# A change to a kernel

A Trainium2 kernel in raw Bass. Each change is traced through the code before it is run; then its result is given, and at the end why.

## The inputs

From the reference program:

~~~python
D_MODEL = 1024
BATCH = 1
SEQ = 256
DEPTH = 2
GRID_W = 64
CTX_LEN = 256
N_EVEN = (DEPTH + 1) // 2
N_ODD = DEPTH // 2
EPS = 1e-6
ROPE_BASE = 10000.0
BLOCK = 128
F_GROUPS = 4
F_GROUP_DIM = 128
F_WIDTH = F_GROUPS * F_GROUP_DIM
MLA_HEADS = 8
MLA_NOPE = 64
MLA_ROPE = 32
MLA_V = 64
MLA_Q_RANK = 384
MLA_KV_RANK = 256
MLA_WIDTH = MLA_HEADS * MLA_V
MLA_SCALE = 1.0 / math.sqrt(MLA_NOPE + MLA_ROPE)
EVEN_SPLITS = (F_WIDTH, F_WIDTH, MLA_Q_RANK, MLA_KV_RANK, MLA_ROPE, MLA_WIDTH)
EVEN_IN = sum(EVEN_SPLITS)
KV_COL0 = 2 * F_WIDTH + MLA_Q_RANK
KV_COL1 = KV_COL0 + MLA_KV_RANK + MLA_ROPE
EVEN_OUT = F_WIDTH + MLA_WIDTH
GQA_HEADS = 16
GQA_KV_HEADS = 4
GQA_GROUP = GQA_HEADS // GQA_KV_HEADS
GQA_HEAD_DIM = 64
WINDOW = 128
GQA_Q = GQA_HEADS * GQA_HEAD_DIM
GQA_KV = GQA_KV_HEADS * GQA_HEAD_DIM
GQA_WIDTH = GQA_Q
GQA_SCALE = 1.0 / math.sqrt(GQA_HEAD_DIM)
ODD_SPLITS = (GQA_Q, GQA_KV, GQA_KV, GQA_WIDTH)
ODD_IN = sum(ODD_SPLITS)
HEAD_DIM = 64
N_BRANCH = 4
def setup_inputs(seed=0):
    out = dict(first_inputs(seed))
    for name, value in second_inputs(seed + 1).items():
        if name != "x":
            out[name + "_2"] = value
    return out
def setup_inputs(seed=0):
    import zlib
    import numpy as np
    out = dict(_drawn_inputs(seed))
    spreads = {}
    factors = {'ctx': 3.235,
     'b_mod': 4.642,
     'norm_g': 8.0,
     'e_q_norm': 8.0,
     'e_w_qb': 4.067,
     'e_kv_norm': 8.0,
     'o_sink': 8.0,
     'b_ada_2': 3.238,
     'pool_scale_2': 24.47,
     'b_up_2': 8.0}
    for name, (base, spread) in spreads.items():
        noise = np.random.default_rng([zlib.crc32(name.encode()), seed]).standard_normal(out[name].shape)
        drawn = base * np.exp(spread * noise) if base else spread * noise
        out[name] = __import__('jax').numpy.asarray(drawn.astype(out[name].dtype))
    for name, factor in factors.items():
        out[name] = (out[name] * factor).astype(out[name].dtype)
    return out
~~~

## The kernel

This version passes the check below. Parts that the changes do not touch are left out, as marked.

~~~python
from contextlib import ExitStack
import concourse.bass as bass
from concourse import mybir
F32 = mybir.dt.float32
F32R = mybir.dt.float32r
I32 = mybir.dt.int32
ALU = mybir.AluOpType
ACT = mybir.ActivationFunctionType
AX_X = mybir.AxisListType.X
P = 128
D = 1024
KD = D // P
N = 256
TC = N // P
TALL = 2 * TC
COLS = 512
# ... lines 17 to 38 left out
R_CB, R_FQ, R_GT, R_UP, R_CW, R_PS, R_N = 0, 6, 10, 42, 74, 80, 82
# ... lines 40 to 48 left out
WSLOTS, WCOLS = 3, 4 * COLS
# ... lines 50 to 78 left out
def first_jobs():
    lo, hi, last = (0, 1, 2, 3), (4, 5, 6, 7), (7,)
    jobs = [(("vec",), last)]
# ... lines 82 to 84 left out
    jobs += [(("xT", k), lo) for k in range(4, KD)] + [(("mod rows", 1, 1), lo)]
# ... lines 86 to 113 left out
    jobs += [(("oxT", n), hi if n < 4 else lo) for n in range(KD)]
# ... lines 115 to 130 left out
def layer_jobs(last=False):
    lo, hi = (0, 1, 2, 3), (4, 5, 6, 7)
    jobs = [(("xT", t, b), hi) for t in range(TC) for b in range(2)] + [(("cols",), (7,))]
# ... lines 134 to 149 left out
        if g == 1:
            jobs += mod_jobs(LAYER_MODS, 0, lo)
    jobs += [(("o", h, t), lo) for h in range(2) for t in range(TC)]
    jobs += mod_jobs(LAYER_MODS, 1, (6,)) + mod_jobs(LAYER_MODS, 2, (7,)) + mod_jobs(LAYER_MODS, 3, lo)
    jobs += [(("x2T", t, b), (4 + 2 * t + b,)) for t in range(TC) for b in range(2)]
# ... lines 155 to 161 stand in the diff
            jobs += mod_jobs(LAYER_MODS, 4, lo) + mod_jobs(LAYER_MODS, 5, lo)
    return jobs
CHUNKS_BESIDE = (2, 2, 2, 2, 2, 2, 2)
def gate_jobs(j, group):
    return [((s, j, i), group) for s in ("gate", "prod") for i in range(2)]
def place_jobs(jobs):
    turn, held, place = {}, [0] * 8, {}
    for name, group in jobs:
        n = turn.get(group, 0)
        turn[group] = n + 1
        bank = group[n % len(group)]
        assert name not in place, name
        place[name] = (bank, held[bank])
        held[bank] += 1
# ... lines 176 to 179 left out
COUNTS = {
# ... lines 181 to 184 left out
    "h_ready": (KD, 0), "h_whole": (KD, 0),
    "max_ready": (3 * MH + GH, 8), "exp_done": (GH, 0), "p_ready": (MH + GH, 8),
    "cols_ready": (0, 1), "angles_ready": (1, 0), "rotary_ready": (1, 0),
    "exponent_ready": (1, 0), "ctanh_done": (1, 0), "rotated": (0, 2), "forget_act": (0, 1), "forget_ready": (0, 1),
    "forget_zero": (2, 0), "masks_ready": (1, 0), "silu_ready": (1, 0), "split_free": (len(FIRST_SPLIT), len(SPLIT_SLABS)),
# ... lines 190 to 196 stand in the diff
        self.layer = layer
        self.last = layer == LAYERS - 1
        self.place = FIRST_PLACE if layer is None else LAST_PLACE if self.last else LAYER_PLACE
        self.mods = FIRST_MODS if layer is None else LAYER_MODS
        self.slabs = FIRST_SLABS if layer is None else LAYER_SLABS
# ... lines 202 to 204 left out
    def at(self, name, n):
        return self.of(*COUNTS[name], n)
    def bank(self, job, n):
        b, i = self.place[job]
        return b, self.of(FIRST_HELD[b], LAYER_HELD[b], i + n)
    def slab(self, name):
        n = self.of(len(FIRST_SLABS), len(LAYER_SLABS), self.slabs.index(name))
        return n % WSLOTS, n // WSLOTS
# ... lines 213 to 226 left out
        self.eng, self.sem, self.n, self.start, self.sec = eng, sem, 0, 0, None
    def section(self, sec, per=0):
        self.sec, self.per = sec, per
        self.start, self.n = self.start + self.n, 0
    def link(self, ins):
        self.n += 1
        ins.then_inc(self.sem, 1)
        self.eng.wait_ge(self.sem, self.sec.of(self.start, self.per, self.n))
def program(nc, t, out):
    ctx = ExitStack()
    with ctx:
        def sb(name, shape, dt=F32, where=ctx):
            return where.enter_context(nc.sbuf_tensor(name, shape, dt))
        def sem(name):
            return ctx.enter_context(nc.semaphore(name))
        bank = [ctx.enter_context(nc.psum_tensor(f"bank{b}", [P, COLS], F32)) for b in range(8)]
# ... lines 243 to 246 left out
        mcol = sb("modulation_columns", [P, 2, 2 * KD])
        mcol2 = sb("modulation_columns_2", [P, 2, KD])
# ... lines 249 to 289 left out
        hhigh_e = sb("even_hT_high", [P, KD, 2 * N], F32R, where=project)
        hlow_e = sb("even_hT_low", [P, KD, 2 * N], F32R, where=project)
# ... lines 292 to 297 left out
        def sums(sec, c, v=0):
# ... lines 299 to 303 left out
        whole_e = C3.rearrange("p (k n) -> p k n", k=KD)
# ... lines 305 to 319 left out
        cpad = bigE[:, P + PE_MODS * D:P + PE_MODS * D + KD * 32].rearrange("p (k n) -> p k n", k=KD)
# ... lines 321 to 330 left out
        hhigh_o = sb("odd_hT_high", [P, KD, 2 * N], F32R, where=odd)
        hlow_o = sb("odd_hT_low", [P, KD, 2 * N], F32R, where=odd)
# ... lines 333 to 335 left out
        oyT = sb("odd_yT", [P, KD, N], where=odd)
# ... lines 337 to 341 left out
        oqT = sb("odd_qT", [P, KD, N], where=odd)
# ... lines 343 to 354 left out
        oflat = xn_o[:, :, :].rearrange("p t n -> p (t n)")
        otanh = oflat[:, 2 * 2 * COLS:3 * 2 * COLS].rearrange("p (b n) -> p b n", b=2)
        otmp = oflat[:, 2 * 2 * COLS:3 * 2 * COLS].rearrange("p (b n) -> p b n", b=2)
        fing = oflat[:, 3 * 2 * COLS:4 * 2 * COLS]
        hyb = ExitStack()
# ... lines 360 to 367 stand in the diff
        lrow = sb("layer_rows", [R_N, P], where=hyb)
        lcol = sb("layer_columns", [P, R_N], where=hyb)
        hcol = sb("halved_gate_bias", [P, 32], where=hyb)
        fbias = sb("forget_bias", [FH, 1], where=hyb)
        wpool = sb("pool_weights", [P, 2, P], where=hyb)
        conv = sb("conv_v", [P, 2, N + LINE // 2], where=hyb)
        pooled = sb("pooledT", [P, 2, N], where=hyb)
        fright = sb("forget_of_keys", [P, FH, N], F32R, where=hyb)
        fleft = sb("forget_of_queries", [P, N], F32R, where=hyb)
# ... lines 377 to 380 left out
        late_high = sb("late_weights_high", [P, WCOLS], F32R, where=late)
        late_low = sb("late_weights_low", [P, WCOLS], F32R, where=late)
        late.close()
        qT = sb("qT", [P, 4, N], where=hyb)
        kT = sb("kT", [P, 4, N], where=hyb)
        vr = sb("v", [P, TC, 8, HD], where=hyb)
        prob = sb("prob", [P, 2, 3 * P], where=hyb)
        probT = sb("probT", [P, 2, 3 * P], where=hyb)
        tanhg = sb("gate_tanh", [P, 2, COLS], where=hyb)
        term = sb("branch_terms", [P, 2, COLS], where=hyb)
        rtmp = sb("rotary_products", [P, 2, 8, 16], where=hyb)
        sb("hidden_filler", [P, 240], where=hyb)
# ... lines 393 to 400 left out
        kH = sb("hybrid_constants", [P, KH_SEL], where=hyb)
        forget = sb("forget", [FH, 4, N], where=hyb)
        hyb.close()
        up_parts = [[v[:, :, :, :].rearrange("p b k n -> p (b k n)") for v in (hhigh, hlow)],
                    [v[:, :] for v in (late_high, late_low)]]
        chh, cc = (term[:, i, :].rearrange("p (m n) -> p m n", m=2) for i in range(2))
        whole = merged
        hdn = merged[:, :, :].rearrange("p (b i) n -> p b i n", b=2)
# ... lines 409 to 430 left out
        S = {name: sem(name) for name in COUNTS}
        def w_slab(name, h, l):
# ... lines 433 to 458 left out
            if name[:2] == "up":
# ... lines 460 to 491 left out
        def _(sp):
# ... lines 493 to 523 left out
            for l in range(LAYERS):
                sec = Section(l)
                for name, h in LAYER_SLABS:
                    if l == 0 and (name, h) == ("in0", 0):
                        load_first_biases()
                    if (name, h) == ("o1", 0):
                        b, n = sec.bank(("PV", 3), 1)
                        sp.wait_ge(free[b], n)
                        for part in range(2):
                            sp.dma_start(up_raw[part].rearrange("p (k n) -> p k n", k=4),
                                         w_slab("up0", part, l)[0]).then_inc(late_in[part], 16)
# ... lines 535 to 542 left out
        def _(pool):
            order = Order(pool, S["pool_order"])
            def mod_start(sec, c):
# ... lines 546 to 548 left out
                w, bias, c0 = mod_source(sec, c)
                for v in range(sec.mods[c][1] if sec.layer is not None or c >= PE_MODS else 0):
                    order.link(pool.memset(sums(sec, c, v), 0.0))
                    pool.dma_start(sums(sec, c, v)[0:1, :], bias[c0:c0 + D].unsqueeze(0)).then_inc(acc_init[b], 16)
# ... lines 553 to 649 left out
        def _(pe):
            sec = Section()
            def start(job):
                b, before = sec.bank(job, 0)
                if sec.layer is not None or before > 0:
                    pe.wait_ge(free[b], before)
                return bank[b]
# ... lines 657 to 662 left out
            def product(*args, **kw):
                return track(pe.matmul(*args, **kw))
            def signal(ins, sem):
                assert ins is last[0]
                if last[1]:
                    owed.append(sem)
# ... lines 669 to 671 left out
            def done(ins, job):
                signal(ins, full[sec.bank(job, 0)[0]])
            def copied(job):
                b, n = sec.bank(job, 1)
                pe.wait_ge(free[b], n)
            def pay_owed(job):
                copied(job)
                o = bank[sec.bank(job, 0)[0]]
                while owed:
                    product(o[:, 0:1], ones, ones[:, 0:1], start=True, stop=True)
# ... lines 682 to 687 left out
            def slab(name, h):
                if name == "up0":
                    pe.wait_ge(S["late_low"], sec.at("late_low", h + 1))
                    return [v.rearrange("p (k n) -> p k n", k=4) for v in up_parts[h]]
                slot, before = sec.slab((name, h))
                if is_in_place(name, h):
                    pe.wait_ge(S["even_low"], EVEN_SPLIT.index((name, h)) + 1)
                    return in_place_view(name, h)
                if is_split(name, h):
                    pe.wait_ge(w_free[slot], before + 1)
                    return split_view(sec, name, h)
                pe.wait_ge(w_full[slot], before * 16 + 16)
                return w_view(sec, name, h)
# ... lines 701 to 703 left out
            def product_of_parts(o, a, b, start, stop, skip_group_check=False):
                product(o, a[0], b[0], start=start, stop=False, skip_group_check=skip_group_check)
                product(o, a[0], b[1], start=False, stop=False, skip_group_check=skip_group_check)
                return product(o, a[1], b[0], start=False, stop=stop, skip_group_check=skip_group_check)
            def multiply(o, a, b, **kw):
                if isinstance(a, list):
                    return product_of_parts(o, a, b, **kw)
                return product(o, a, b, **kw)
            def cut(w, k, c0, n):
                if isinstance(w, list):
                    return [part[:, k, c0:c0 + n] for part in w]
                return w[:, k, c0:c0 + n]
            def used(ins, name, h):
                if is_split(name, h):
                    signal(ins, S["split_free"])
                    return
                if is_in_place(name, h):
                    signal(ins, S["even_free"])
                signal(ins, w_free[sec.slab((name, h))[0]])
            def reduce_part(c, *parts):
# ... lines 724 to 726 left out
                for v in parts or range(streams):
                    if rows:
                        for h in range(2):
                            o = start(("mod", c, v, h))
                            ins = product(o[:, :], ones, sums(sec, c, v)[:, COLS * h:COLS * h + COLS],
                                            start=True, stop=True)
                            done(ins, ("mod", c, v, h))
                    else:
                        o = start(("mod", c)) if v == 0 else bank[sec.bank(("mod", c), 0)[0]]
                        for k in range(KD):
                            ins = product(o[:, v * KD + k:v * KD + k + 1], sums(sec, c, v)[:, P * k:P * k + P],
# ... lines 738 to 742 left out
            def features_out(names, jobs, src, ntok, per, width=P, wait=lambda k: None):
                outs = []
                for h in range(2):
                    w = slab(*names[h])
                    for m in range(len(jobs) * per):
                        if m % per == 0 and h == 0:
                            outs.append(start(jobs[m // per]))
                        o = outs[m // per][0:width, (m % per) * ntok:(m % per + 1) * ntok]
                        for k in range(4):
                            if m == 0:
                                wait(4 * h + k)
                            ins = multiply(o, cut(w, k, m * width, width), src(4 * h + k),
                                            start=(h + k + m % per == 0), stop=(h == 1 and k == 3),
                                            skip_group_check=per > 1)
# ... lines 757 to 762 stand in the diff
                for h in range(nh):
                    between(h)
                    w = slab(*names[h])
                    for i, o in enumerate(outs):
                        for k in range(kn):
                            if i == 0:
                                wait(kn * h + k)
# ... lines 770 to 773 left out
                    used(ins, *names[h])
            def tokens_out_by_tile(names, jobs, src, between=lambda i: None):
                for i, job in enumerate(jobs):
                    o = start(job)
                    for h in range(2):
                        pieces = names[h] in IN_PIECES
                        w = first_piece(*names[h]) if pieces else slab(*names[h])
                        for k in range(4):
                            if pieces and k == 2:
                                slab(*names[h])
# ... lines 784 to 787 left out
                        if i == len(jobs) - 1:
                            used(ins, *names[h])
                    between(i)
            def keep_busy(o, n):
                for _ in range(n):
                    product(o[:, 0:N], ones, kst[:, 0:N], start=True, stop=True)
# ... lines 794 to 807 left out
            def start_rows(*chunks):
                for n in chunks:
# ... lines 810 to 815 left out
                    for k in range(4):
                        ins = product(o[32 * k:32 * k + 32, :], cpad[:, 4 * (q % 2) + k, :], w[:, k, :],
                                      start=(q % 2 == 0), stop=(q % 2 == 1), skip_group_check=True)
# ... lines 819 to 822 left out
            def add_quarters(c, half):
                o = start(("mod", c, half))
                copied(("mod rows", c, half))
                for k in range(4):
                    n0 = COLS * half + P * k
                    ins = product(o[:, 2 * k:2 * k + 2], modrow[:, c, n0:n0 + P], quarters, start=True, stop=True)
# ... lines 829 to 834 left out
            turn_x("xT", xn_e, range(4, KD), TALL)
            def h_e(k):
                return [hhigh_e[:, k, :], hlow_e[:, k, :]]
            def h_e_tokens(k, i):
                return [part[:, k, P * i:P * i + P] for part in (hhigh_e, hlow_e)]
            def h_e_ready(k):
                pe.wait_ge(S["h_ready"], k + 1)
            def both(h):
                return [(h, 0), (h, 1)]
            fin = [start(("fin", m)) for m in range(4)]
            keep_busy(fin[0], 3)
            for half in range(2):
                w = slab("fin", half)
                for k in range(4):
                    h_e_ready(4 * half + k)
                    for m, o in enumerate(fin):
# ... lines 851 to 869 left out
            for g in range(5):
                if g < 4:
                    o = start(("f1", g))
                    for s in range(2):
                        for part in range(2):
                            ch = KE_CH + P * part
                            ins = product(o[:, P * s:P * s + P], fT[:, g, s, P * part + 1:P * part + P + 1],
                                          kE[:, ch:ch + P], start=(part == 0), stop=(part == 1),
                                          skip_group_check=True)
# ... lines 879 to 881 left out
                if g > 0:
                    copied(("f1", g - 1))
                    o = start(("f2", g - 1))
                    for s in range(2):
                        for part in range(2):
                            seq = KE_SEQ + N * part
                            ins = product(o[:, N * s:N * s + N], dft1[:, (g - 1) % 2, s, P * part:P * part + P],
                                          kE[:, seq:seq + N], start=(part == 0), stop=(part == 1),
                                          skip_group_check=True)
# ... lines 891 to 931 left out
            for h in range(MH + 2):
# ... lines 933 to 946 left out
                if h >= 3 and h % 2 == 1:
# ... lines 948 to 960 left out
                    for kb in range(TC):
                        for j in range(2):
                            r, a = HD * j, 2 * g + j
                            ins = product(pv[r:r + HD, N:2 * N], ev[:, TC + kb, NOPE * a:NOPE * a + NOPE],
                                          probT_e[:, j, 2, N * kb:N * kb + N], start=(kb == 0), stop=(kb == 1),
                                          skip_group_check=True)
# ... lines 967 to 981 left out
            tokens_out(both("eout0"), [("eout", 0, i) for i in range(TALL)], eyT_tokens, COLS,
                       wait=lambda k: copied(("PV", k - 4)) if k >= 4 else None)
# ... lines 984 to 996 left out
            def h_split(stream):
                def wait(k):
                    if k % 2 == 0:
                        pe.wait_ge(S["u_ready"], 4 * stream + k // 2 + 1)
                return wait
# ... lines 1002 to 1006 left out
            tokens_out(both("oq0"), [("oq", 0, i) for i in range(TC)], h_tokens, COLS, wait=h_split(0),
                       between=turn_context)
            tokens_out(both("oq1"), [("oq", 1, i) for i in range(TC)], h_tokens, COLS)
            tokens_out(both("okv"), [("okv", i) for i in range(TALL)], h_tokens, COLS, wait=h_split(1))
# ... lines 1011 to 1030 left out
            for g in range(2):
                features_out(both(f"og{g}"), [("og", 2 * g), ("og", 2 * g + 1)],
                             lambda k: [hhigh_o[:, k, 0:N], hlow_o[:, k, 0:N]], N, 2,
                             wait=turn_first if g == 1 else lambda k: None)
# ... lines 1035 to 1037 left out
            def first_pairs(i, o):
                for k in range(4):
                    copied(("OPV", k))
                    ins = multiply(o[:, :], oyT_tokens(k, i), cut(slab("oout0", 0), k, 0, COLS),
                                   start=(k == 0), stop=False)
                if i == TC - 1:
                    used(ins, "oout0", 0)
            for p in range(GPAIRS + 2):
                if p < GPAIRS:
# ... lines 1047 to 1050 left out
                    for (i, j), o in tiles.items():
                        r = HD * j
                        product(o[:, :], oqT[r:r + HD, p, P * i:P * i + P], okT[r:r + HD, g, :],
                                  start=True, stop=True)
                    for j in range(2):
                        for i in range(TC):
                            o, other = tiles[i, j], P * (1 - i)
                            ins = product(o[:, other:other + P], masks[:, 0, :], masks[:, 1 + i, :],
                                            start=False, stop=True, skip_group_check=True)
                            done(ins, ("OS", p, i, j))
                if p >= 2:
# ... lines 1062 to 1067 left out
                    if p == GPAIRS + 1:
                        oout.append(start(("oout", 0, 1)))
# ... lines 1070 to 1073 left out
                    for kb in range(TALL):
                        for j in range(2):
                            r = HD * j
                            ins = product(pv[r:r + HD, 0:N], ov[:, kb, HD * g:HD * g + HD],
# ... lines 1078 to 1101 left out
            w = slab("oout0", 1)
            for i, o in enumerate(oout):
                for k in range(4, KD):
                    if i == 0:
                        copied(("OPV", k))
                    ins = multiply(o[:, :], oyT_tokens(k, i), cut(w, k - 4, 0, COLS), start=False, stop=(k == KD - 1))
                done(ins, ("oout", 0, i))
            used(ins, "oout0", 1)
            tokens_out_by_tile(both("oout1"), [("oout", 1, i) for i in range(TC)], oyT_tokens)
            def columns_of_sums(c, o, ks):
                for k in ks:
                    ins = product(o[:, k:k + 1], sums(sec, c)[:, P * k:P * k + P], ones[:, 0:1], start=True, stop=True)
                return ins
            def columns_and_constants(c, idle, after):
                slot, before = sec.chunk(c, 3)
                pe.wait_ge(m_free[slot], before + 1)
                o = start(("mod", c))
                columns_of_sums(c, o, range(4))
                keep_busy(idle, 1)
                ins = columns_of_sums(c, o, range(4, KD))
                done(ins, ("mod", c))
                signal(ins, S["acc_used"])
                keep_busy(idle, after)
            copied(("OPT", GPAIRS - 1, 1, 1))
            columns_and_constants(7, bank[sec.bank(("OPT", GPAIRS - 1, 1, 1), 0)[0]], 1)
# ... lines 1127 to 1132 stand in the diff
                        if k % 2 == 0:
                            pe.wait_ge(S["u_ready"], sec.at("u_ready", 4 * n + k // 2 + 1))
                    return wait
                def turn_tile(tt, name="xT", n0=0):
                    pe.wait_ge(S["xn_ready"], sec.at("xn_ready", n0 + tt + 1))
# ... lines 1138 to 1142 left out
                def first_tile(o, tt, h, ks=range(4)):
                    w = slab("in2", h)
                    copied(("xT", tt, h))
                    for k in ks:
                        ins = product(o[:, :], whole[:, 4 * h + k, P * tt:P * tt + P], w[:, k, :],
# ... lines 1148 to 1150 left out
                    if tt == TC - 1:
                        used(ins, "in2", h)
# ... lines 1153 to 1165 left out
                def mixed_tile(name, parts, wait=lambda k: None):
                    outs = [start(p[0]) for p in parts]
                    for h in range(2):
                        w = slab(name, h)
                        for (job, c0, n, tok), o in zip(parts, outs):
                            for m in range(2):
                                for k in range(4):
                                    first, final = h + k == 0, h == 1 and k == 3
                                    if m == 0 and c0 == 0:
                                        wait(4 * h + k)
                                    if tok:
                                        ins = multiply(o[:, n * m:n * m + n], ui(4 * h + k, m), cut(w, k, c0, n),
                                                        start=first and m == 0, stop=final, skip_group_check=True)
                                    else:
                                        ins = multiply(o[:, N * m:N * m + N], cut(w, k, c0 + P * m, P),
                                                        u(4 * h + k), start=first and m == 0, stop=final,
                                                        skip_group_check=True)
                            if h == 1:
                                done(ins, job)
                        used(ins, name, h)
# ... lines 1186 to 1190 left out
                for h in range(2):
                    w = slab("forget", h)
# ... lines 1193 to 1197 left out
                    used(ins, "forget", h)
# ... lines 1199 to 1208 left out
                for m in range(2):
                    o = start(("poolT", m))
                    for g in range(2):
                        for i in range(TC):
                            c = HD * (2 * m + g)
                            ins = product(o[HD * g:HD * g + HD, 0:N], pin[:, i, c:c + HD],
                                            poolm[:, i, 2 * m + g, :], start=(i == 0), stop=(i == TC - 1))
                    done(ins, ("poolT", m))
                def mix_pools():
# ... lines 1218 to 1221 left out
                    for m in range(2):
                        ins = product(o[:, N * m:N * m + N], wpool[:, m, :], pooled[:, m, :], start=True, stop=True)
# ... lines 1224 to 1240 left out
                def gate_tile(j):
                    features_out(both(f"gate{j}"), [("gate", j, 0), ("gate", j, 1)], u, N, 2,
                                 wait=lambda k: between_halves(j, k))
# ... lines 1244 to 1260 left out
                for g in range(8):
                    if g < 4:
# ... lines 1263 to 1265 left out
                        tiles = [start(("S", g, j)) for j in range(2)]
                        for i in range(TC):
                            c, n = P * i, P * (i + 1)
                            for j, o in enumerate(tiles):
                                r = HD * j
                                product(o[:, c:c + n], qT[r:r + HD, g, P * i:P * i + P], kT[r:r + HD, g, 0:n],
                                          start=(i == 0), stop=True, skip_group_check=True)
                        if g == 2:
                            pe.wait_ge(S["forget_ready"], sec.at("forget_ready", 1))
                        for j, o in enumerate(tiles):
                            for i in range(TC):
                                c, n = P * i, P * (i + 1)
                                if g >= 2:
                                    f = 2 * (g - 2) + j
                                    product(o[:, c:c + n], fleft[0:FROWS, P * i:P * i + P], fright[0:FROWS, f, 0:n],
                                              start=False, stop=True, skip_group_check=True)
                                ins = product(o[:, c + n - P:c + n], masks[:, 0, :], masks[:, 1, :], start=False,
                                                stop=True, skip_group_check=True)
# ... lines 1284 to 1296 left out
                tokens_out(both("o0"), [("o", 0, i) for i in range(TC)], ui, COLS, wait=u_split(1))
                tokens_out_by_tile(both("o1"), [("o", 1, i) for i in range(TC)], ui)
                def sums_of_second():
# ... lines 1300 to 1304 left out
                    def row(h):
                        ins = product(rows[h][:, :], ones, sums(sec, 3)[:, COLS * h:COLS * h + COLS],
# ... lines 1307 to 1312 left out
                    ins = columns_of_sums(1, o, range(4, KD))
# ... lines 1314 to 1319 left out
                    ins = columns_of_sums(2, o, range(4, KD))
# ... lines 1321 to 1325 left out
                keep_busy(start(("up", 0, 0)), 3)
                def up_of_tile(o, tt, ks):
                    for k in ks:
                        if k == 6:
                            pe.wait_ge(S["late_low"], sec.at("late_low", 3))
                        if k % 4 == 0:
                            pe.wait_ge(S["u_ready"], sec.at("u_ready", 8 + 2 * tt + k // 4 + 1))
                        ins = multiply(o[:, :], ui(k, tt), cut(slab("up0", k // 4), k % 4, 0, COLS),
                                       start=(k == 0), stop=(k == KD - 1))
                    if KD - 1 in ks:
                        done(ins, ("upt", tt))
                def turn_up(outs, tt):
                    copied(("upt", tt))
                    for i, o in enumerate(outs):
# ... lines 1340 to 1342 left out
                        if tt == TC - 1:
                            done(ins, ("up", 0, i))
# ... lines 1345 to 1347 left out
                up_of_tile(o, 0, range(4, KD))
                o = start(("upt", 1))
                up_of_tile(o, 1, range(4))
                firsts_up = [start(("up", 0, i)) for i in range(2)]
                turn_up(firsts_up, 0)
                up_of_tile(o, 1, range(4, KD))
                def finish_first(k):
                    if k == 3:
# ... lines 1356 to 1363 stand in the diff
                        d = j - 1
                        pe.wait_ge(S["hdn_ready"], sec.at("hdn_ready", d + 1))
                        def down_part(w, s, i, h):
                            for k in range(2):
                                if d == 7 and s == 1 and k == 1:
                                    slab("down7", 1)
                                hid = [part[:, d % 2, 2 * s + k, P * i:P * i + P] for part in (hhigh, hlow)]
                                ins = multiply(downs[i, h][:, :], hid, cut(w, k, COLS * h, COLS),
                                                start=(d + s + k == 0), stop=(d == 7 and s + k == 2))
                            return ins
                        if d < 7:
                            for s in range(2):
                                w = slab(f"down{d}", s)
# ... lines 1377 to 1379 left out
                                used(ins, f"down{d}", s)
                        else:
                            if sec.last:
                                copied(("up", 7, 0))
                                keep_busy(bank[sec.bank(("up", 7, 0), 0)[0]], 2)
                            for i in range(TC):
                                for h, s in ((0, 0), (1, 0), (0, 1), (1, 1)):
                                    w = first_piece("down7", 1) if s == 1 else slab("down7", 0)
                                    ins = down_part(w, s, i, h)
                                    if s == 1:
                                        done(ins, ("down", i, h))
                                    if i + h == 2:
                                        used(ins, "down7", s)
                if sec.last:
                    pay_owed(("down", 1, 1))
                else:
                    copied(("up", 7, 1))
                    for c in (4, 5):
                        columns_and_constants(c, bank[sec.bank(("up", 7, 1), 0)[0]], 1)
        @block.scalar
        def _(act):
            sec = Section()
            order = Order(act, S["act_order"])
            order.section(sec)
            def ready(job):
                b, n = sec.bank(job, 1)
                act.wait_ge(full[b], n)
                return bank[b]
            def release(ins, job):
                ins.then_inc(free[sec.bank(job, 0)[0]], 1)
# ... lines 1410 to 1423 left out
            def copied(job):
                b, n = sec.bank(job, 1)
                act.wait_ge(free[b], n)
            def high_part(name, h):
                slot, before = sec.slab((name, h))
# ... lines 1429 to 1440 left out
            def high(*names):
# ... lines 1442 to 1446 left out
            def modulate_stream(v):
                for n in range(4 * v, 4 * v + 4):
# ... lines 1449 to 1451 left out
                    for j in range(2):
                        k = 2 * (n % 4) + j
                        ins = act.activation(whole_o(n)[:, j, :], o[:, N * j:N * j + N], ACT.Identity,
                                             bias=mcol[:, 0, v * KD + k:v * KD + k + 1],
                                             scale=mcol[:, 1, v * KD + k:v * KD + k + 1])
                    release(ins, ("oxT", n))
# ... lines 1458 to 1462 left out
            def gate_rows(c, dst, scale=1.0, parts=(0,)):
                for v in parts:
                    for h in range(2):
                        o = ready(("mod", c, v, h))
                        ins = act.activation(dst[v][:, COLS * h:COLS * h + COLS], o[:, :], ACT.Copy, scale=scale)
                        release(ins, ("mod", c, v, h))
            def copy_out(job, dst, src, scale=1.0):
                release(act.activation(dst, src, ACT.Copy, scale=scale), job)
            def high_e(name, h):
                slot, before = sec.slab((name, h))
# ... lines 1473 to 1504 left out
            act.wait_ge(S["h_ready"], KD)
# ... lines 1506 to 1600 left out
            for p in range(GPAIRS + 1):
                b = p % 2
                for j in range(2):
                    if p < GPAIRS:
# ... lines 1605 to 1612 left out
                        act.activation(esink[:, b, TC * j:TC * j + TC], negmax[:, b, TC * j:TC * j + TC], ACT.Exp,
                                       bias=sink[:, 0, h:h + 1]).then_inc(S["exp_done"], 1)
# ... lines 1615 to 1624 left out
            def load_rows(l):
                act.dma_start(lrow[R_CB:R_FQ, :], rows_of(l, t["b_in_2"], BW, 3 * BW)).then_inc(lrow_in, 16)
                act.dma_start(lrow[R_FQ:R_GT, :], rows_of(l, t["b_in_2"], 7 * BW, 2 * BW)).then_inc(lrow_in, 16)
                act.dma_start(lrow[R_GT:R_UP, :], rows_of(l, t["b_in_2"], GATE0, 4 * D)).then_inc(lrow_in, 16)
                act.dma_start(lrow[R_UP:R_CW, :], rows_of(l, t["b_up_2"], 0, DFF)).then_inc(lrow_in, 16)
# ... lines 1630 to 1671 left out
            for l in range(LAYERS):
                sec = Section(l)
                order.section(sec)
                def modulate_block(name, tt, b, cols):
                    o = ready((name, tt, b))
                    for n in range(4):
                        k = 4 * b + n
                        ins = act.activation(whole[:, k, P * tt:P * tt + P], o[:, P * n:P * n + P], ACT.Identity,
                                             bias=cols[:, 0, k:k + 1], scale=cols[:, 1, k:k + 1])
# ... lines 1681 to 1697 left out
                def add_columns(job, dst, row):
                    o = ready(job)
                    for m in range(2):
                        ins = act.activation(dst[:, m, :], o[:, N * m:N * m + N], ACT.Identity,
                                             bias=lcol[:, row + m:row + m + 1])
                    release(ins, job)
# ... lines 1704 to 1708 left out
                high("in4", "forget")
# ... lines 1710 to 1719 left out
                act.activation(forget[:, 0, :], o[0:FH, 0:N], ACT.Identity, bias=fbias[:, 0:1])
                ins = act.activation(forget[:, 1, :], o[0:FH, 0:N], ACT.Abs, bias=fbias[:, 0:1])
                release(ins, ("forget",))
# ... lines 1723 to 1729 left out
                act.activation(forget[:, 3, :], forget[:, 2, :], ACT.Ln, bias=1.0).then_inc(S["forget_act"], 1)
                def gate_tanh(j):
                    for i in range(2):
# ... lines 1733 to 1737 left out
                        for m in range(2):
                            c = 4 * j + 2 * i + m
                            ins = act.activation(tanhg[:, i, N * m:N * m + N], o[:, N * m:N * m + N], ACT.Tanh,
                                                 bias=hcol[:, c:c + 1], scale=0.5)
                        release(ins, ("gate", j, i))
                def high_late(h):
                    act.wait_ge(late_in[h], l * 16 + 16)
                    act.activation(up_parts[h][0], up_raw[h], ACT.Copy).then_inc(S["late_high"], 1)
                for g in range(8):
                    if g < 4:
                        for j in range(2):
                            o = ready(("S", g, j))
                            act.wait_ge(S["max_ready"], sec.at("max_ready", 2 * g + j + 1))
                            for i in range(TC):
                                c, n = P * i, P * (i + 1)
                                ins = act.activation(prob[:, j, c:c + n], o[:, c:c + n], ACT.Exp,
                                                     bias=negmax[:, j, i:i + 1], accum_out=esum[:, j, i:i + 1])
                            release(ins, ("S", g, j))
# ... lines 1756 to 1776 left out
                high("up1")
# ... lines 1778 to 1785 left out
                load_norm(l, 2)
                copied(("o", 1, 1))
                gate_rows(3, [grow1])
                for tt in range(TC):
                    copy_out(("upt", tt), tanhg[:, tt, :], ready(("upt", tt))[:, :])
# ... lines 1791 to 1803 stand in the diff
                        load_rows(l + 1)
                        load_biases(l + 1)
                        load_pools(l + 1)
                if not sec.last:
                    squares_of_tile(sec, 3, 0)
                    normal_tile(sec, 0, 6)
        @block.vector
        def _(dve):
# ... lines 1812 to 1815 left out
            def ready(job):
                b, n = sec.bank(job, 1)
                dve.wait_ge(full[b], n)
                return bank[b]
            def release(ins, job):
                ins.then_inc(free[sec.bank(job, 0)[0]], 1)
            def copied(job):
                b, n = sec.bank(job, 1)
                dve.wait_ge(free[b], n)
            def gemv(c, q):
# ... lines 1826 to 1833 left out
                for k in range(2):
                    for v in range(streams):
                        a = sums(sec, c, v)
                        col = (V_C + 8 * v if first_block else V_C2) + 2 * q + k
                        ins = dve.scalar_tensor_tensor(out=a, in0=w[:, k, :], scalar=ccol[:, col:col + 1], in1=a,
                                                       op0=ALU.mult, op1=ALU.add)
# ... lines 1840 to 1844 left out
            def rsqrt(m, n, mean_square, eps=RMS_EPS):
                v = nwt[:, 0, 0:n]
                if mean_square:
                    link(dve.tensor_tensor(v, mv[:, 0:n, 0], mv[:, 0:n, 0], ALU.mult))
                    ins = dve.scalar_tensor_tensor(out=v, in0=mv[:, 0:n, 1], scalar=eps, in1=v,
                                                   op0=ALU.add, op1=ALU.add)
                else:
                    ins = dve.tensor_scalar(v, mv[:, 0:n, 1], eps, None, ALU.add)
# ... lines 1853 to 1855 left out
            def statistics(i, parts):
                for j, p in enumerate(parts):
                    ins = dve.bn_stats(stat[:, i, 6 * j:6 * j + 6], p)
                link(ins)
                return dve.bn_aggr(mv[:, i, :], stat[:, i, 0:6 * len(parts)])
            def mod_columns(c, dst, scale, gains=None):
                _, streams, _ = sec.mods[c]
                o = ready(("mod", c))
                for v in range(streams):
                    src, d = o[:, KD * v:KD * v + KD], dst[:, scale, KD * v:KD * v + KD]
                    if not scale:
                        ins = dve.tensor_copy(d, src)
                    elif gains is None:
                        ins = dve.tensor_scalar(d, src, 1.0, None, ALU.add)
                    else:
                        ins = dve.scalar_tensor_tensor(out=d, in0=src, scalar=1.0, in1=gains, op0=ALU.add,
                                                       op1=ALU.mult)
                release(ins, ("mod", c))
            def start_columns(c, h):
                o = ready(("mod", c, h))
                cols = mcol[:, c, :].rearrange("p (v k) -> p v k", v=2)[:, :, 4 * h:4 * h + 4]
                k0 = V_BM + KD * c + 4 * h
                bias = vcol[:, k0:k0 + 4].unsqueeze(1).broadcast_to([P, 2, 4])
                ins = dve.tensor_tensor(cols, o[:, 0:8].rearrange("p (k v) -> p v k", v=2), bias, ALU.add)
                if c == 1:
                    link(ins)
                    gains = vcol[:, V_NG + 4 * h:V_NG + 4 * h + 4]
                    for v in range(2):
                        ins = dve.scalar_tensor_tensor(out=cols[:, v, :], in0=cols[:, v, :], scalar=1.0, in1=gains,
                                                       op0=ALU.add, op1=ALU.mult)
                release(ins, ("mod", c, h))
            def low_e(name, h):
                n = EVEN_SPLIT.index((name, h))
                dve.wait_ge(S["even_high"], n + 1)
                slot, _ = sec.slab((name, h))
# ... lines 1891 to 1944 left out
            def low(name, *parts):
# ... lines 1946 to 2078 left out
                    dve.tensor_reduce(negmax[:, b, 2:4], ready(("S", h, 2))[:, :].rearrange("p (i n) -> p i n", i=2),
                                      AX_X, ALU.max, negate=True).then_inc(S["max_ready"], 1)
# ... lines 2081 to 2240 left out
            for l in range(LAYERS):
# ... lines 2242 to 2272 left out
                def rotary_tile(i):
                    add_rows(("mqk", i), mqk[:, i:i + 1, :], 1, 1, COLS)
                    copied(("mqk", i))
                    part = mqk[:, i, :].rearrange("p (h n) -> p h n", h=8)[:, :, 0:16].rearrange(
# ... lines 2277 to 2286 left out
                dve.tensor_scalar(hcol[:, :], lcol[:, R_GT:R_UP], 0.5, None, ALU.mult).then_inc(S["cols_ready"], 1)
# ... lines 2288 to 2366 left out
                for g in range(8):
# ... lines 2368 to 2378 left out
                    def values_out(a):
                        o = ready(("PV", a))
                        release(dve.tensor_copy(yT[:, 2 + a // 2, a % 2, :], o[:, 0:N]), ("PV", a))
                    if 1 <= g <= 3:
                        values_out(g - 1)
                    if g < 7:
                        low(f"gate{g + 1}", 0)
                        if g == 4:
                            values_out(3)
                        low(f"gate{g + 1}", 1)
                    else:
                        low("o0", 0)
# ... lines 2391 to 2399 left out
                low("o0", 1)
# ... lines 2401 to 2403 left out
                def low_late(h, c0, n):
                    hi, lo = (v[:, c0:c0 + n] for v in up_parts[h])
                    dve.wait_ge(S["late_high"], sec.at("late_high", h + 1))
                    dve.tensor_tensor(lo, up_raw[h][:, c0:c0 + n], hi.bitcast(F32), ALU.subtract
                                      ).then_inc(S["late_low"], 1)
                low("o1", 0)
                low_late(0, 0, WCOLS)
                low_late(1, 0, WCOLS // 2)
                low("o1", 1)
                def halves_of_tile(job, i, h):
                    cols = slice(COLS * h, COLS * h + COLS)
# ... lines 2415 to 2418 left out
                def scaled(i, m, sum_out=None):
                    y = inverse(m, i)
                    return dve.scalar_tensor_tensor(out=x[:, i, :], in0=x[:, i, :], scalar=y, in1=lnrow[:, 1, :],
                                                    op0=ALU.mult, op1=ALU.add, accum_out=sum_out)
# ... lines 2423 to 2458 left out
                for b in range(2):
                    split_block("x2T", 1, b)
                low("up1")
                if not sec.last:
                    gemv(4, 0)
# ... lines 2464 to 2472 stand in the diff
                        low(f"up{j + 1}" if j < 7 else "down7")
                    if not sec.last and j < 7:
                        gemv(4 + (j + 1) // 4, (j + 1) % 4)
                copied(("mod", 3, 0, 1))
                dve.wait_ge(ln_in, l * 64 + 64)
# ... lines 2478 to 2534 left out
def kernel(**inputs):
# ... lines 2536 to 2541 left out
    for name, a in [(n, inputs[n]) for n in _INS] + list(tables().items()):
        a = _np.ascontiguousarray(a)
        arrays[f"in_{name}_dram"] = a
        args[name] = nc.dram_tensor(f"in_{name}_dram", a.shape, _mybir.dt.from_np(a.dtype), kind="ExternalInput").ap()
# ... lines 2546 to 2549 left out
~~~

## The check

Each version is built for the chip and then run in the instruction-level simulator with its race detector on. The run must end, and the outputs must be finite and agree with the reference within bounds. A version can fail by a data race, a semaphore race, a deadlock, NaN or inf, wrong values, a read of memory that it has not written, or a refusal by the build. The simulator fills memory that was never written with NaN and refuses most reads of bytes that still belong to an earlier tile. The race detector takes semaphore waits and drains, with what follows from them, as order. Queue order serves between TensorE's matmuls and transposes, except in the row-tile case below; on another engine it does not order a compute instruction's write after an earlier compute instruction's read, whatever the distance. It also counts as data races, when nothing orders them, two engines on one PSUM bank and 32-partition quadrant, reads included; two matmuls from different row tiles of one tiling mode into one bank and quadrant; and two Pool instructions in which different Q7 cores both read or both write the same 16 partitions, the cores being counted from each operand's start partition. A wait on an engine's compute instruction covers its earlier compute instructions. Most reads of SBUF or PSUM bytes last written under another tensor's name are refused, padding included.

## Change 1, to the kernel above

~~~diff
--- before.py
+++ after.py
@@ -155,7 +155,7 @@
     jobs += [(("upt", t), (4 + t,)) for t in range(TC)]
     for j in range(9):
         if j < 8:
-            jobs += [(("up", j, i), lo) for i in range(2)]
+            jobs += [(("up", j, i), lo) for i in range(2 if j == 0 else 4)]
         if j == 1:
             jobs += [(("down", t, h), (4 + 2 * t + h,)) for t in range(TC) for h in range(2)]
         if j == 8 and not last:
@@ -190,7 +190,7 @@
     "piece_high": (0, len(IN_PIECES)), "piece_low": (0, len(IN_PIECES)),
     "high_ready": (len(FIRST_SPLIT), len(SPLIT_SLABS)), "u_ready": (KD, 12),
     "affine": (2, 4), "squares": (2, 4), "var_ready": (9, 4), "root_ready": (11, 8), "ctx_squares": (1, 0), "tile_out": (0, 0), "conv_ready": (0, 1), "merged": (0, 12), "sel_ready": (0, 1), "hdn_ready": (0, 8),
-    "late_high": (0, 2), "late_low": (0, 3),
+    "late_high": (0, 2), "late_low": (0, 3), "up_terms": (0, 4 * 7),
 }
 class Section:
     def __init__(self, layer=None):
@@ -360,8 +360,8 @@
         xn = sb("xn", [P, TC, D], where=hyb)
         whigh = sb("weights_high", [P, SSLOTS, WCOLS], F32R, where=hyb)
         wlow = sb("weights_low", [P, SSLOTS, WCOLS], F32R, where=hyb)
-        uhigh = sb("uT_high", [P, KD, N], F32R, where=hyb)
-        ulow = sb("uT_low", [P, KD, N], F32R, where=hyb)
+        uparts = sb("uT_parts", [P, KD, 2, N], F32R, where=hyb)
+        uhigh, ulow = (uparts[:, :, part, :] for part in range(2))
         merged = sb("mergedT", [P, KD, N], where=hyb)
         lnrow = sb("norm_rows", [P, 2, D], where=hyb)
         brow = sb("bias_rows", [P, 5, BW], where=hyb)
@@ -757,6 +757,24 @@
                         if h == 1 and m % per == per - 1:
                             done(ins, jobs[m // per])
                     used(ins, *names[h])
+            def features_of_parts(names, jobs, parts, high_of, wait=lambda k: None):
+                outs = []
+                for h in range(2):
+                    high, low = slab(*names[h])
+                    for m, job in enumerate(jobs):
+                        if h == 0:
+                            outs.append(start(job))
+                        for k in range(4):
+                            if m == 0:
+                                wait(4 * h + k)
+                            c = slice(P * m, P * m + P)
+                            product(outs[m][:, :], high[:, k, c], parts(4 * h + k), start=(h + k == 0), stop=False,
+                                    skip_group_check=True)
+                            ins = product(outs[m][:, 0:N], low[:, k, c], high_of(4 * h + k), start=False,
+                                          stop=(h == 1 and k == 3), skip_group_check=True)
+                        if h == 1:
+                            done(ins, job)
+                    used(ins, *names[h])
             def tokens_out(names, jobs, src, width, c0=0, kn=4, wait=lambda k: None, between=lambda h: None):
                 outs = [start(j) for j in jobs]
                 nh = len(names)
@@ -1127,6 +1145,8 @@
             for l in range(LAYERS):
                 sec = Section(l)
                 u = lambda k: [uhigh[:, k, :], ulow[:, k, :]]
+                u_pair = lambda k: uparts[:, k, :, :].rearrange("p s n -> p (s n)")
+                u_high = lambda k: uhigh[:, k, :]
                 ui = lambda k, i: [uhigh[:, k, P * i:P * i + P], ulow[:, k, P * i:P * i + P]]
                 def u_split(n):
                     def wait(k):
@@ -1356,8 +1376,8 @@
                         turn_up(firsts_up, 1)
                 for j in range(9):
                     if 1 <= j < 8:
-                        features_out(both(f"up{j}"), [("up", j, 0), ("up", j, 1)], u, N, 2,
-                                     wait=finish_first if j == 1 else lambda k: None)
+                        features_of_parts(both(f"up{j}"), [("up", j, m) for m in range(4)], u_pair, u_high,
+                                          wait=finish_first if j == 1 else lambda k: None)
                     if j == 1:
                         downs = {(i, h): start(("down", i, h)) for i in range(TC) for h in range(2)}
                     if j >= 1:
@@ -1791,13 +1811,18 @@
                 for j in range(8):
                     if j > 0:
                         high(f"down{j - 1}")
-                    for i in range(2):
+                    for i in range(2 if j == 0 else 0):
                         o = ready(("up", j, i))
                         for m in range(2):
                             c = R_UP + 4 * j + 2 * i + m
                             ins = act.activation(hdn[:, j % 2, 2 * i + m, :], o[:, N * m:N * m + N], ACT.Relu,
                                                  bias=lcol[:, c:c + 1])
                         release(ins, ("up", j, i))
+                    for m in range(4 if j > 0 else 0):
+                        o = ready(("up", j, m))
+                        c = R_UP + 4 * j + m
+                        act.activation(hdn[:, j % 2, m, :], o[:, 0:N], ACT.Identity, bias=lcol[:, c:c + 1]
+                                       ).then_inc(S["up_terms"], 1)
                     if j > 0:
                         high(f"up{j + 1}" if j < 7 else "down7")
                     if j == 2 and not sec.last:
@@ -2464,9 +2489,19 @@
                 for j in range(8):
                     if j > 0:
                         low(f"down{j - 1}")
-                    copied(("up", j, 1))
                     hid, hi, lo = (v[:, j % 2, :, :] for v in (hdn, hhigh, hlow))
-                    link(dve.tensor_tensor(hid, hid, hid, ALU.mult))
+                    if j == 0:
+                        copied(("up", 0, 1))
+                        link(dve.tensor_tensor(hid, hid, hid, ALU.mult))
+                    else:
+                        for m in range(4):
+                            o = ready(("up", j, m))
+                            dve.wait_ge(S["up_terms"], sec.at("up_terms", 4 * (j - 1) + m + 1))
+                            ins = dve.tensor_tensor(hid[:, m, :], hid[:, m, :], o[:, N:2 * N], ALU.add)
+                            release(ins, ("up", j, m))
+                        copied(("up", j, 3))
+                        link(dve.scalar_tensor_tensor(out=hid, in0=hid, scalar=0.0, in1=hid, op0=ALU.max,
+                                                      op1=ALU.mult))
                     link(dve.tensor_copy(hi, hid))
                     dve.tensor_tensor(lo, hid, hi.bitcast(F32), ALU.subtract).then_inc(S["hdn_ready"], 1)
                     if j > 0:
~~~

### Trace

1. Hunks in order.
 - `layer_jobs`: `up j` for j ≥ 1 takes four jobs, not two, in group `lo` = banks 0..3. `("up", 0, i)` keeps two.
 - `COUNTS`: new semaphore `up_terms`, (0, 28).
 - SBUF: `uT_high` and `uT_low` become `uparts` [P, KD, 2, N], with `uhigh` and `ulow` as views.
 - TensorE: new `features_of_parts`, one bank per 128 hidden features.
 - TensorE: `u_pair`, `u_high`.
 - TensorE loop: `up1` to `up7` call the new function.
 - ScalarE: for j > 0 an Identity of `o[:, 0:N]` into `hdn`, with `up_terms` +1.
 - VectorE: for j > 0 adds `o[:, N:2 * N]`, releases the bank, then does max and multiply in one instruction.

2. SBUF space and views. The two tensors held KD*N*4 = 8192 bytes per partition each. `uparts` holds 8*2*256*4 = 16384 bytes, so there is no growth. `uparts[:, k, :, :].rearrange("p s n -> p (s n)")` is 512 contiguous elements: high in 0..255, low in 256..511. A view such as `uhigh[:, k, :]` still has unit step inside. The lines that write them are left out, but they go through the same names.

3. Arithmetic of `features_of_parts`. The product with `high[:, k, c]` is 128 x 512 and fills the bank: high·uhigh in columns 0:256, high·ulow in 256:512. The product with `low[:, k, c]` adds low·uhigh in 0:256. `start=(h + k == 0)` is true only on the first product of each m, and its 512 columns are all written. The Trainium skill's PSUM page says `first_mm` clears the whole bank's bits over the quadrants written, so later products accumulate. 512 columns is one bank, a legal output. The sum of both halves is the same three-part product as before. Closed.

4. Banks, first trip. Call the bank of `("up", 0, 0)` a, modulo 4. `mod_jobs(LAYER_MODS, 3, lo)` comes before it, with jobs `("mod", 3, 0, h)` on a+2 and a+3. Then `("up", 1, 0..3)` lie on a+2, a+3, a, a+1. Can `start(("up", 1, 2))` block for ever? It waits for the ScalarE release of `("up", 0, 0)`, which needs `turn_up(firsts_up, 1)`. That sits in `finish_first(3)`, called at m = 0, k = 3, before m = 2 starts. `gate_rows(3, [grow1])` has released a+2 and a+3 before the j loop of ScalarE. No cycle.

5. Middle trip, j = 4. `start(("up", 4, m))` waits on the release of `("up", 3, m)`, now from VectorE. VectorE reaches it after `low("down2")`, waits `ready`, then `up_terms` at 4*(3-1)+m+1 = 9..12. ScalarE has raised it 4 times each for j = 1, 2, 3, so 12 after j = 3. Last trip: 4*6+3+1 = 28, which equals the per-layer count. Each bank job gets exactly one `free` increment: ScalarE for j = 0, VectorE otherwise. Closed.

6. Do ScalarE and VectorE meet on one bank? ScalarE reads `o[:, 0:N]` and its completion raises `up_terms`. VectorE reads `o[:, N:2 * N]` only after `dve.wait_ge(S["up_terms"], ...)`. Ordered. VectorE has one PSUM input and one SBUF input, which is legal.

7. `hdn` hazards. ScalarE rewrites `hdn[:, j % 2]` at j while VectorE read it at j-2. `full` of `("up", j, m)` comes from matmuls issued after TensorE waited for `hdn_ready` of d = j-2, raised by the `lo` subtraction. TensorE's wait comes before those matmuls, so the reads are finished. On VectorE, `copied(("up", j, 3))` waits on the last add and covers the earlier three before the combined instruction reads `hid`. max(x, 0)*x is the square of the Relu. The following copy and subtraction each come after a `link`. `hhigh` of j-2 was read by downs issued before `up j`, and matmuls complete in order, so that is closed too.

8. Who else uses the banks of `up 7`? At the end of a layer that is not the last:
 `copied(("up", 7, 1))`
 `for c in (4, 5): columns_and_constants(c, bank[sec.bank(("up", 7, 1), 0)[0]], 1)`.
 The jobs of mods 4 and 5 follow in group `lo` right after `up 7`. `columns_and_constants` uses a single job `("mod", c)`. The body of `mod_jobs` is left out, but no other name is started for these columns.

9. Before the change `up 7` held banks b and b+1, and `mod 4` and `mod 5` held b+2 and b+3, so the idle bank b+1 was neither. After it, `up 7` holds b, b+1, b+2, b+3. `("mod", 4)` therefore lands on b and `("mod", 5)` on b+1. The idle bank is still that of `("up", 7, 1)`, b+1. It is now the bank of `mod 5`.

10. Run c = 4. `start` waits on the release of `("up", 7, 0)` and the columns go to b. `keep_busy` writes b+1, already freed by `copied(("up", 7, 1))`. Harmless.

11. Run c = 5. `o` is bank b+1. `columns_of_sums(c, o, range(4))` writes columns 0..3. `keep_busy(idle, 1)` then issues `product(o[:, 0:N], ones, kst[:, 0:N], start=True, stop=True)` into columns 0..255 of the same bank, destroying columns 0..3. Columns 4..7 are then written and `done(ins, ("mod", 5))` attaches `full[b+1]` to the last of them. After that `keep_busy(idle, after)` with after = 1 writes columns 0..255 once more.

12. Is that last write ordered with the reader? `mod_columns` does `o = ready(("mod", c))`, a wait on `full[b]`, then VectorE reads `o[:, KD * v:KD * v + KD]`. The wait covers the column products, not the later `keep_busy`. `signal(ins, S["acc_used"])` may be owed to a later product, but the reader does not wait on it by any printed line. TensorE waits for nothing between `done` and `keep_busy`. So the matmul write and the VectorE read share bank and quadrants with nothing ordering them. The exact place of the `mod_columns` call for mod 5 is left out. A preceding wait on a later TensorE result could order the pair, though then the columns would be overwritten for sure.

13. Does this branch run? It needs a layer that is not the last. The code keeps `LAYER_PLACE` and `LAST_PLACE` apart and loads `l + 1`, so `LAYERS` is more than one. The last layer uses `("up", 7, 0)` as idle after `copied`, followed by no `mod` job, and is fine.

14. Weighing. The new four-bank path itself closes. The stale idle bank in the tail collides with `("mod", 5)`. Two faults follow: overwritten modulation columns, wrong on every schedule, and an unordered TensorE write beside the VectorE read of that bank, which the race detector would report before any output is compared. The forecast is a data race in PSUM, with wrong values as the alternative if an unseen wait orders the read.

Verdict before the run: it fails with a data race (chance of passing: 4 in 100).

### Result

The version failed with a data race.

~~~text
PsumBankConflict: PSUM bank conflict (core 0): DVE READ(bank2) and the earlier PE WRITE(bank2) both use PSUM bank 2, partitions 0-31, and nothing orders them: the earlier instruction is PE instruction #4173 and engine DVE is only synchronized with PE instructions through #4172.
Prior Instruction I-5696 :  PE Matmult out=[dt.float32@bank2_set:[[512, 128], [1, 256]]] in=[dt.float32@constants_set:[[714, 128], [1, 256]], dt.float32@constants_set+128:[[714, 128], [1, 128]]] start_tensor_calc=True stop_tensor_calc=True tile_size=(128, 128) tile_position=(0, 0)  update:S[acc_used]++1
Current Instruction I-11822 : DVE TensorScalarPtr wait:S[bank_full2]>=55 out=[dt.float32@modulation_columns_set+16:[[32, 128], [1, 8]]] in=[dt.float32@bank2_set:[[512, 128], [1, 8]], 1] op0=AluOpType.add reverse0=False op1=AluOpType.bypass reverse1=False apply_transpose=False is_tensor_scalar_addr=False is_scalar_tensor_tensor=False is_tensor_tensor_scan=False negate_second_output=False  update:S[bank_free2]++1
~~~

## Trying a fix

Steps 9, 11 and 12 found it: PE #4173 is the trailing `keep_busy`, carrying the owed `acc_used`, on bank 2 beside the DVE read for mod 5. The idle bank must hold neither mod 4 nor mod 5; that of `("up", 7, 3)`, once released, does.

~~~diff
--- before.py
+++ after.py
@@ -1414,7 +1414,7 @@
                     pay_owed(("down", 1, 1))
                 else:
-                    copied(("up", 7, 1))
+                    copied(("up", 7, 3))
                     for c in (4, 5):
-                        columns_and_constants(c, bank[sec.bank(("up", 7, 1), 0)[0]], 1)
+                        columns_and_constants(c, bank[sec.bank(("up", 7, 3), 0)[0]], 1)
         @block.scalar
         def _(act):
~~~

Mods 4 and 5 follow `up 7` in `lo`, on the banks of its jobs 0 and 1, so the bank of job 3 has no pending reader. VectorE releases job 3 before `hdn_ready` of j = 7, which TensorE has already awaited, so the new wait cannot block. No semaphore count or SBUF size changes. The remaining risk is a fault in left-out lines that the first message hid, such as another idle bank or a wait on `up` jobs. Chance of passing: 86 in 100.

The patched version passed the check.

The run reported no race, and the outputs agree; the patched version was not run on a chip. The patch cures the fault and keeps the four-bank path. That the read is mod 5's, and that each chunk takes one `lo` job, rests on the left-out body of `mod_jobs`, though the pass agrees.

## Why change 1 failed

The Trainium skill's PSUM page gives the deciding rule: accesses of two engines to one bank and quadrant must be kept apart by semaphores, per bank and not per address. A `full` signal covers the product that carries it and not a later `keep_busy`. Before the change the two jobs of `up 7` left mods 4 and 5 to the other two banks.

A chip would be harmed. By the code, the earlier `keep_busy(idle, 1)` already overwrites columns 0..3 with `start=True`, and the trailing write raises `PSUM_COLLISION` where it overlaps the VectorE read in time. Not run on a chip.

The trace in hindsight. The forecast of a data race was right. Steps 9 to 12 decided it, and they hold. Step 8 rested on the left-out body of `mod_jobs` (one job per chunk), and step 13 inferred more than one layer; the reported pair supports both. Step 12 left open whether `acc_used` is owed to a later product and where `mod_columns` is called. The message settles the first, since the trailing product carries that semaphore. It does not place the call, but it shows that no earlier wait orders the read. The overwritten columns of step 11 were not reported by any run, since the race came first; the patched version has neither fault.

To carry over. When a change alters how many jobs a rotating bank group serves, recompute the bank of every later job and of every scratch or idle write that names a bank through an old job, such as `("up", 7, 1)` here.
